# Weight-prefetch staging slots for the output projection, the first weight load's queue and position, and the placement of one gate projection

A Trainium2 kernel in Tile, reviewed for correctness before it was run.

## The reference

~~~python
import math
import jax, jax.numpy as jnp
from jax import lax
import numpy as np
D_MODEL = 2048
BATCH = 1
SEQ = 512
DEPTH = 1
D_MIX = D_MODEL
A_HEADS = 8
A_QK_DIM = 64
A_V_DIM = 2 * A_QK_DIM
A_WIDTH = A_HEADS * A_V_DIM
B_HEADS = 8
B_LAT = 256
B_V_DIM = 128
B_WIDTH = B_HEADS * B_V_DIM
IDX_HEADS = 16
IDX_DIM = 64
TOPK_MAX = 256
N_BUCKETS = 32
MAX_DISTANCE = 128
N_BIAS_HEADS = A_HEADS + B_HEADS
Q_BLOCK = 128
EPS = 1e-6
IN_SIZES = (
    2 * A_HEADS * A_QK_DIM,
    2 * A_HEADS * A_QK_DIM,
    A_HEADS * A_V_DIM,
    A_WIDTH,
    B_HEADS * B_LAT,
    B_LAT,
    B_WIDTH,
    IDX_HEADS * IDX_DIM,
    IDX_DIM,
    IDX_HEADS,
)
N_IN = 2 * A_HEADS * A_QK_DIM * 2 + A_HEADS * A_V_DIM + A_WIDTH + B_HEADS * B_LAT + B_LAT + B_WIDTH + IDX_HEADS * IDX_DIM + IDX_DIM + IDX_HEADS
kernel_name = "hymba_diff_dsa_hybrid_layer"
def _split_points():
    pts, acc = [], 0
    for s in IN_SIZES[:-1]:
        acc += s
        pts.append(acc)
    return pts
def rmsnorm(x, g):
    xf = x.astype(jnp.float32)
    y = xf * lax.rsqrt(jnp.mean(xf * xf, axis=-1, keepdims=True) + EPS)
    return (y * g.astype(jnp.float32)).astype(x.dtype)
def t5_bucket(dist):
    n = jnp.maximum(dist, 0)
    max_exact = N_BUCKETS // 2
    nf = jnp.maximum(n, 1).astype(jnp.float32)
    large = max_exact + (jnp.log(nf / max_exact) / math.log(MAX_DISTANCE / max_exact)
                         * (N_BUCKETS - max_exact)).astype(jnp.int32)
    large = jnp.minimum(large, N_BUCKETS - 1)
    return jnp.where(n < max_exact, n, large)
def diff_attention(q, k, v, bias_tab, lam, sub_g, lam_init):
    B, T = q.shape[0], q.shape[1]
    scale = A_QK_DIM ** -0.5
    pos = jnp.arange(T)
    neg = jnp.finfo(jnp.float32).min
    def block(i):
        q0 = i * Q_BLOCK
        qb = lax.dynamic_slice_in_dim(q, q0, Q_BLOCK, axis=1)
        tq = q0 + jnp.arange(Q_BLOCK)
        dist = tq[:, None] - pos[None, :]
        bias = jnp.transpose(bias_tab[t5_bucket(dist)], (2, 0, 1))
        logits = jnp.einsum('btchd,bschd->bchts', qb, k).astype(jnp.float32) * scale + bias
        logits = jnp.where(dist >= 0, logits, neg)
        p = jax.nn.softmax(logits, axis=-1)
        a = p[:, 0] - lam * p[:, 1]
        return jnp.einsum('bhts,bshd->bthd', a.astype(v.dtype), v)
    o = lax.map(block, jnp.arange(T // Q_BLOCK))
    o = jnp.transpose(o, (1, 0, 2, 3, 4)).reshape(B, T, A_HEADS, A_V_DIM)
    return rmsnorm(o, sub_g) * (1.0 - lam_init)
def dsa_attention(q, ckv, iq, ik, iw, bias_tab, w_uv):
    B, T = q.shape[0], q.shape[1]
    S = ckv.shape[1]
    topk = min(TOPK_MAX, S // 4)
    scale = B_LAT ** -0.5
    idx_scale = IDX_DIM ** -0.5
    head_w_scale = IDX_HEADS ** -0.5
    pos = jnp.arange(S)
    neg = jnp.finfo(jnp.float32).min
    gather = jax.vmap(lambda c, s: c[s])
    def block(i):
        q0 = i * Q_BLOCK
        qb = lax.dynamic_slice_in_dim(q, q0, Q_BLOCK, axis=1)
        iqb = lax.dynamic_slice_in_dim(iq, q0, Q_BLOCK, axis=1)
        iwb = lax.dynamic_slice_in_dim(iw, q0, Q_BLOCK, axis=1)
        tq = q0 + jnp.arange(Q_BLOCK)
        rel = jax.nn.relu(jnp.einsum('bthd,bsd->bths', iqb, ik).astype(jnp.float32) * idx_scale)
        score = jnp.einsum('bths,bth->bts', rel, iwb.astype(jnp.float32) * head_w_scale)
        score = jnp.where(pos[None, None, :] <= tq[None, :, None], score, neg)
        _, sel = lax.top_k(score, topk)
        valid = sel <= tq[None, :, None]
        kv_sel = gather(ckv, sel)
        bias = bias_tab[t5_bucket(tq[None, :, None] - sel)]
        logits = (jnp.einsum('bthc,btkc->bhtk', qb, kv_sel).astype(jnp.float32) * scale
                  + jnp.transpose(bias, (0, 3, 1, 2)))
        logits = jnp.where(valid[:, None], logits, neg)
        p = jax.nn.softmax(logits, axis=-1)
        o_lat = jnp.einsum('bhtk,btkc->bthc', p.astype(kv_sel.dtype), kv_sel)
        return jnp.einsum('bthc,hcd->bthd', o_lat, w_uv)
    o = lax.map(block, jnp.arange(T // Q_BLOCK))
    return jnp.transpose(o, (1, 0, 2, 3, 4)).reshape(B, T, B_HEADS, B_V_DIM)
def setup_inputs(seed: int = 0) -> dict:
    key = jax.random.key(seed)
    ks = jax.random.split(key, 16)
    f32 = jnp.float32
    nrm = lambda k, shape, s: (jax.random.normal(k, shape, f32) * s)
    return {
        "x": nrm(ks[0], (BATCH, SEQ, D_MODEL), 1.0),
        "norm_pre_g": 1.0 + nrm(ks[1], (DEPTH, D_MODEL), 0.02),
        "w_in": nrm(ks[2], (DEPTH, D_MODEL, N_IN), D_MODEL ** -0.5),
        "lambda_q1": nrm(ks[3], (DEPTH, A_QK_DIM), 0.1),
        "lambda_k1": nrm(ks[4], (DEPTH, A_QK_DIM), 0.1),
        "lambda_q2": nrm(ks[5], (DEPTH, A_QK_DIM), 0.1),
        "lambda_k2": nrm(ks[6], (DEPTH, A_QK_DIM), 0.1),
        "subln_g": 1.0 + nrm(ks[7], (DEPTH, A_V_DIM), 0.02),
        "kv_norm_g": 1.0 + nrm(ks[8], (DEPTH, B_LAT), 0.02),
        "idx_k_norm_g": 1.0 + nrm(ks[9], (DEPTH, IDX_DIM), 0.02),
        "w_uv": nrm(ks[10], (DEPTH, B_HEADS, B_LAT, B_V_DIM), B_LAT ** -0.5),
        "rel_bias": nrm(ks[11], (N_BUCKETS, N_BIAS_HEADS), 0.1),
        "w_out": nrm(ks[12], (DEPTH, D_MIX, D_MODEL), D_MIX ** -0.5),
        "norm_post_g": 1.0 + nrm(ks[13], (DEPTH, D_MODEL), 0.02),
    }
def reference(x, norm_pre_g, w_in, lambda_q1, lambda_k1, lambda_q2, lambda_k2, subln_g,
              kv_norm_g, idx_k_norm_g, w_uv, rel_bias, w_out, norm_post_g):
    B, T, _ = x.shape
    pts = _split_points()
    bias_a = rel_bias[:, :A_HEADS]
    bias_b = rel_bias[:, A_HEADS:]
    for l in range(DEPTH):
        lam_init = 0.8 - 0.6 * math.exp(-0.3 * l)
        h = rmsnorm(x, norm_pre_g[l])
        proj = jnp.einsum('btd,dn->btn', h, w_in[l])
        qa, ka, va, za, qb, ckv, zb, iq, ik, iw = jnp.split(proj, pts, axis=-1)
        lam = (jnp.exp(jnp.sum(lambda_q1[l].astype(jnp.float32) * lambda_k1[l].astype(jnp.float32)))
               - jnp.exp(jnp.sum(lambda_q2[l].astype(jnp.float32) * lambda_k2[l].astype(jnp.float32)))
               + lam_init)
        o_a = diff_attention(qa.reshape(B, T, 2, A_HEADS, A_QK_DIM),
                             ka.reshape(B, T, 2, A_HEADS, A_QK_DIM),
                             va.reshape(B, T, A_HEADS, A_V_DIM),
                             bias_a, lam, subln_g[l], lam_init)
        o_a = o_a.reshape(B, T, A_WIDTH) * jax.nn.silu(za)
        o_b = dsa_attention(qb.reshape(B, T, B_HEADS, B_LAT),
                            rmsnorm(ckv, kv_norm_g[l]),
                            iq.reshape(B, T, IDX_HEADS, IDX_DIM),
                            rmsnorm(ik, idx_k_norm_g[l]),
                            iw, bias_b, w_uv[l])
        o_b = o_b.reshape(B, T, B_WIDTH) * jax.nn.silu(zb)
        y = jnp.einsum('btm,md->btd', jnp.concatenate([o_a, o_b], axis=-1), w_out[l])
        x = x + rmsnorm(y, norm_post_g[l])
    return x
_drawn_inputs = setup_inputs
def setup_inputs(seed=0):
    import zlib
    import numpy as np
    out = dict(_drawn_inputs(seed))
    spreads = {}
    factors = {'lambda_q1': 2.949,
     'lambda_q2': 8.0,
     'subln_g': 3.86,
     'kv_norm_g': 8.0,
     'idx_k_norm_g': 4.453,
     'norm_post_g': 3.92}
    for name, (base, spread) in spreads.items():
        noise = np.random.default_rng([zlib.crc32(name.encode()), seed]).standard_normal(out[name].shape)
        drawn = base * np.exp(spread * noise) if base else spread * noise
        out[name] = __import__('jax').numpy.asarray(drawn.astype(out[name].dtype))
    for name, factor in factors.items():
        out[name] = (out[name] * factor).astype(out[name].dtype)
    return out
~~~

## The kernel before

This version passed the check below.

~~~python
import math
import numpy as np
from concourse import bass, mybir
from concourse.masks import make_identity
F32 = mybir.dt.float32
F32R = mybir.dt.float32r
AF = mybir.ActivationFunctionType
OP = mybir.AluOpType
PSUM = bass.MemoryType.PSUM
DRAM = bass.MemoryType.DRAM
T = 512
D = 2048
KT = 16
H = 8
EPS = 1e-6
NB = 32
MAXD = 128
BIG = 3.4028234663852886e38
TOPK = 128
LEAD = 600
CUTS = ((0, 1), (1, 3), (3, 6), (6, 9), (9, 12), (12, 14), (14, 16))
CK = 336
def hybrid_layer(tc, xT, xn, wck, wT, wva, wuv, wo, vecs, gpost, lams, relb, oneh, out):
    nc = tc.nc
    from contextlib import ExitStack
    with ExitStack() as st:
        S = st.enter_context(tc.tile_pool(name="s", bufs=1))
        P = st.enter_context(tc.tile_pool(name="p", bufs=1, space=PSUM))
        DR = st.enter_context(tc.tile_pool(name="d", bufs=1, space=DRAM))
        def proj_bank():
            return P.tile([128, 512], F32, name="pj", bufs=3)
        def lg_bank():
            return P.tile([128, 512], F32, name="lg", bufs=2)
        def tr_bank():
            return P.tile([128, 512], F32, name="tr", bufs=2)
        def av_bank():
            return P.tile([128, 512], F32, name="av", bufs=1)
        def tmp(name="tq", bufs=2):
            return S.tile([128, 512], F32, name=name, bufs=bufs)
        def bcast(ap, n):
            return bass.AP(tensor=ap.tensor, offset=ap.offset, ap=[[0, 128], [1, n]])
        units = []
        def unit(ap, shape):
            units.append((ap, shape))
        for a, b in CUTS:
            unit(wck[:, a * CK:b * CK], (b - a, CK))
        for u in [8] + [x for m in range(8) for x in (m, 9 + m)] + list(range(17, 24)):
            for hf in range(2):
                unit(wT[u, hf], (8, 128))
        nxt = 24
        for p in range(2):
            for kq in range(8):
                unit(wva[p, kq], (2, 512))
        for _ in range(16):
            for hf in range(2):
                unit(wT[nxt, hf], (8, 128))
            nxt += 1
        for pr in range(4):
            unit(wuv[pr], (2, 256))
            for _ in range(4):
                for hf in range(2):
                    unit(wT[nxt, hf], (8, 128))
                nxt += 1
        plain = len(units)
        B11, B12, B21, B22, T1, T2, T3, T4 = range(8)
        tw = {(p, f, u): DR.tile([128, 1024], F32, name=f"tw{p}{f}{u}")
              for p in range(2) for f in (T1, T2, T3, T4) for u in range(4)}
        ORDER = [[(B11, u) for u in range(4)] + [(f, u) for f in (T4, B21) for u in range(3)] + [(T4, 3), (B21, 3)]
                 + [(f, u) for f in (T1, T2, T3, B22) for u in range(4)],
                 [(f, u) for f in (B11, T2, T3, T4, T1, B22, B21) for u in range(4)]]
        for p in range(2):
            for f, u in ORDER[p]:
                unit(wo[p, f, u] if f < 4 else tw[p, f, u], (2, 512))
        stage, ready, flags = {}, {}, {"begin": None, "limit": plain + 2}
        pos = {"load": 0, "split": 0, "use": 0}
        def lead():
            b = flags["begin"]
            return 0 if b is None else max(0, min(LEAD, tc.cur_priority - b))
        ring = [("wf", 2)] * 2
        def load_to(n):
            while pos["load"] < min(n, len(units), flags["limit"]):
                i = pos["load"]
                ap, shp = units[i]
                c = shp[0] * shp[1]
                if flags["begin"] is None:
                    nm, bf = "qk", 4
                else:
                    nm, bf = ring[0]
                    ring.append(ring.pop(0))
                with tc.high_priority(lead()):
                    if nm == "e":
                        stage[i] = [S.tile([128, 512], F32, name=nm, bufs=bf) for _ in range(2)]
                    else:
                        stage[i] = [S.tile([128, 1024], F32, name=nm, bufs=bf)[:, :c]]
                    m = c // len(stage[i])
                    for q, t in enumerate(stage[i]):
                        nc.sync.dma_start(t, ap[:, q * m:(q + 1) * m] if m < c else ap)
                pos["load"] += 1
        def combine(p, u):
            def add(dst, src):
                nc.gpsimd.dma_start(tw[p, dst, u], wo[p, src, u] if src < 4 else tw[p, src, u], accum_op=OP.add,
                                    max_dma_last_dim=1024)
            for dst, src in ((T1, B11), (T3, B12), (T2, B11), (T4, B21)):
                nc.gpsimd.dma_start(tw[p, dst, u], wo[p, src, u])
            add(T1, B12)
            add(T3, B22)
            yield
            add(T2, T3)
            add(T4, T2)
            yield
        def split_to(n):
            while pos["split"] < min(n, len(units), flags["limit"]):
                i = pos["split"]
                load_to(i + 1)
                nk, n1 = units[i][1]
                t = stage.pop(i)
                if i < len(units) - 4:
                    w = [S.tile([128, 1024], F32R, name=nm, bufs=3) for nm in ("wh", "wl")]
                    w = [[x[:, :nk * n1]] for x in w]
                else:
                    k0 = 2 * (i - len(units) + 4)
                    w = [[S.tile([128, 512], F32R, name=f"{nm}{k0 + k}") for k in range(2)] for nm in ("hh", "hl")]
                m = nk * n1 // max(len(w[0]), len(t))
                def pieces(tiles):
                    return [x[:, o:o + m] for x in tiles for o in range(0, x.shape[1], m)]
                with tc.high_priority(lead()):
                    for src, x, y in zip(pieces(t), pieces(w[0]), pieces(w[1])):
                        nc.scalar.copy(x, src)
                        nc.vector.tensor_tensor(y, src, x.bitcast(F32), op=OP.subtract)
                per = nk // len(w[0])
                ready[i] = [[x[k // per][:, k % per * n1:(k % per + 1) * n1] for k in range(nk)] for x in w]
                pos["split"] += 1
        def use(ahead=3):
            i = pos["use"]
            pos["use"] += 1
            if ahead:
                load_to(i + ahead + (3 if i >= plain else 1))
                split_to(i + ahead)
            return ready.pop(i)
        warm = S.tile([128, 1], F32, name="warm")
        nc.vector.memset(warm, 0.0)
        nc.scalar.activation(warm, warm, AF.Silu)
        idle = S.tile([128, 256], F32, name="pt2a")
        nc.vector.memset(idle, 0.0)
        pre = av_bank()
        for _ in range(4):
            nc.tensor.matmul(pre[:, :256], idle[:, :128], idle, start=True, stop=True)
        onec = S.tile([128, 1], F32, name="onec")
        nc.vector.memset(onec, 1.0)
        ident = S.tile([128, 128], F32, name="ident")
        make_identity(nc, ident)
        gp = S.tile([128, KT + 4], F32, name="gp")
        kg, ig = gp[:, KT:KT + 2], gp[:64, KT + 3:KT + 4]
        xts, hh, hl = [], [], []
        ckp = [lg_bank(), lg_bank(), proj_bank()]
        def triple(ps, a, b, x, y, k):
            nc.tensor.matmul(ps, a, x, start=(k == 0), stop=False)
            nc.tensor.matmul(ps, a, y, start=False, stop=False)
            nc.tensor.matmul(ps, b, x, start=False, stop=(k == KT - 1))
        for n, (ka, kb) in enumerate(CUTS):
            for k in range(ka, kb):
                t = S.tile([128, 512], F32, name=f"go{k}")
                nc.sync.dma_start(t, xT[k])
                xts.append(t)
                if k == 0:
                    nc.sync.dma_start(gp, vecs)
                    load_to(1)
                if k + 1 < KT and k + 1 == kb - 1:
                    load_to(n + 2)
            for k in range(ka, kb):
                a = S.tile([128, 512], F32R, name=f"hh{k}")
                b = S.tile([128, 512], F32R, name=f"hl{k}")
                nc.scalar.activation(a, xts[k], AF.Copy, scale=gp[:, k:k + 1])
                nc.vector.scalar_tensor_tensor(b, xts[k], gp[:, k:k + 1], a.bitcast(F32),
                                               op0=OP.mult, op1=OP.subtract)
                hh.append(a)
                hl.append(b)
            split_to(n + 1)
            wh, wl = use(0)
            for k in range(ka, kb):
                for u in range(3):
                    cs = slice(u * 128, min(u * 128 + 128, CK))
                    triple(ckp[u][:cs.stop - cs.start], wh[k - ka][:, cs], wl[k - ka][:, cs], hh[k], hl[k], k)
        flags["begin"] = tc.cur_priority
        mhalf = S.tile([128, 4], F32, name="mhalf")
        nc.vector.memset(mhalf, -0.5)
        def rstd(dst, ssq, n):
            nc.vector.tensor_scalar(dst, ssq, 1.0 / n, EPS, op0=OP.mult, op1=OP.add)
            flags["pool"] = nc.gpsimd.tensor_tensor(dst, dst, mhalf[:, :dst.shape[1]], op=OP.pow)
        def spread(row, bank):
            for i in range(4):
                nc.tensor.transpose(bank[:, i * 128:(i + 1) * 128], row[:, i:i + 1].to_broadcast([128, 128]), ident)
        ssx = S.tile([128, 8], F32, name="ssx")
        for i in range(4):
            for hf in range(2):
                t = S.tile([128, 1024], F32, name="v", bufs=3)
                nc.sync.dma_start(t, xn[i * 128:(i + 1) * 128, hf * 1024:(hf + 1) * 1024])
                nc.scalar.activation(t, t, AF.Square, accum_out=ssx[:, hf * 4 + i:hf * 4 + i + 1])
        rx = S.tile([128, 4], F32, name="rx")
        nc.vector.tensor_tensor(rx, ssx[:, 0:4], ssx[:, 4:8], op=OP.add)
        rstd(rx, rx, D)
        rB = S.tile([128, 512], F32, name="rB")
        bank = av_bank()
        spread(rx, bank)
        nc.scalar.copy(rB, bank)
        def proj_T(n0=0):
            ps = proj_bank()
            kk = 0
            while kk < KT:
                wh, wl = use()
                for a, b in zip(wh, wl):
                    triple(ps[:, n0:], a, b, hh[kk][:, n0:], hl[kk][:, n0:], kk)
                    kk += 1
            return ps
        def pair(name, bufs):
            return S.tile([128, 2, 512], F32R, name=name, bufs=bufs)
        def split(dst, src):
            nc.scalar.copy(dst[0], src)
            nc.vector.tensor_tensor(dst[1], src, dst[0].bitcast(F32), op=OP.subtract)
        def stacked(dst, t, c0=0):
            for g in range(2):
                r, o = slice(g * 64, g * 64 + 64), slice(64 - g * 64, 128 - g * 64)
                nc.scalar.copy(dst[r, g, c0:], t[r, c0:])
                nc.vector.tensor_tensor(dst[o, g, c0:], t[r, c0:], dst[r, g, c0:].bitcast(F32), op=OP.subtract)
        kz = S.tile([128, 2, 512], F32R, name="kz")
        for g in range(2):
            nc.gpsimd.memset(kz[64 - g * 64:128 - g * 64, g, :].bitcast(F32), 0.0)
        def dots(banks, q, k, kl, i):
            w = 128 * (i + 1)
            ts = slice(i * 128, w)
            for g in range(2):
                nc.tensor.matmul(banks[g][:, :w], q[:, g, ts], k[g][:, :w], start=True, stop=False)
            for g in range(2):
                nc.tensor.matmul(banks[g][:, :w], q[:, g, ts], kl[:, g, :w], start=False, stop=True)
        def scaled(ps, scale, n0=0):
            t = tmp()
            nc.vector.scalar_tensor_tensor(t[:, n0:], ps[:, n0:], scale, rB[:, n0:], op0=OP.mult, op1=OP.mult)
            return t
        ssq = P.tile([128, 4], F32, name="av", bufs=1)
        cks = []
        for u in range(2):
            t = S.tile([128, 512], F32, name="e", bufs=2)
            nc.vector.tensor_tensor(t, ckp[u], rB, op=OP.mult)
            cks.append(t)
        sqs = []
        for u in range(2):
            sq = tmp()
            nc.scalar.activation(sq, cks[u], AF.Square)
            sqs.append(sq)
        for i in range(4):
            for u in range(2):
                nc.tensor.matmul(ssq[:, i:i + 1], sqs[u][:, i * 128:(i + 1) * 128], onec, start=(u == 0), stop=(u == 1))
        rc = S.tile([128, 4], F32, name="rc")
        rstd(rc, ssq, 256)
        rcB = av_bank()
        spread(rc, rcB)
        ck = []
        for u in range(2):
            nc.vector.scalar_tensor_tensor(cks[u], cks[u], kg[:, u:u + 1], rcB, op0=OP.mult, op1=OP.mult)
            c = pair(f"ck{u}", 1)
            split((c[:, 0, :], c[:, 1, :]), cks[u])
            ck.append(c)
        ps = ckp[2]
        ikt = S.tile([128, 512], F32, name="strip", bufs=2)
        nc.vector.tensor_tensor(ikt[:80, :], ps[:80, :], rB[:80, :], op=OP.mult)
        sq = tmp()
        nc.scalar.activation(sq[:64, :], ikt[:64, :], AF.Square)
        ssi = P.tile([128, 4], F32, name="av", bufs=1)
        for i in range(4):
            nc.tensor.matmul(ssi[:, i:i + 1], sq[:64, i * 128:(i + 1) * 128], onec[:64, :], start=True, stop=True)
        ri = S.tile([128, 4], F32, name="ri")
        rstd(ri, ssi, 64)
        riB = av_bank()
        spread(ri, riB)
        iw = S.tile([128, 3, 16], F32, name="iw")
        pw = P.tile([128, 3, 16], F32, name="av", bufs=1)
        for i in range(3):
            nc.tensor.transpose(pw[:, i, :], ikt[64:80, (i + 1) * 128:(i + 2) * 128], ident[64:80, 64:80])
        nc.vector.tensor_scalar(iw, pw, 1.0 / 32, None, op0=OP.mult)
        ikn = S.tile([64, 512], F32, name="pt0b")
        nc.vector.scalar_tensor_tensor(ikn, ikt[:64, :], ig, riB[:64, :], op0=OP.mult, op1=OP.mult)
        ik = S.tile([128, 512], F32R, name="qk", bufs=4)
        for g in range(2):
            nc.scalar.copy(ik[g * 64:g * 64 + 64, :], ikn)
        for g in range(2):
            nc.vector.tensor_tensor(kz[g * 64:g * 64 + 64, g, :], ikn, ik[0:64, :].bitcast(F32), op=OP.subtract)
        rb = S.tile([NB, 16], F32, name="rb")
        nc.sync.dma_start(rb, relb)
        oh = S.tile([NB, 512], F32, name="pt0b")
        nc.sync.dma_start(oh, oneh)
        pb = tr_bank()
        nc.tensor.matmul(pb[:16, :], rb, oh, start=True, stop=True)
        bv = S.tile([16, 640], F32, name="v", bufs=3)
        nc.vector.memset(bv[:, 512:640], -BIG)
        nc.vector.tensor_copy(bv[:, :512], pb[:16, :])
        bd = DR.tile([16, 640], F32, name="bd")
        nc.gpsimd.dma_start(bd, bv)
        W = 768
        def strip(h):
            d = DR.tile([128, W], F32, name="table", bufs=2)
            nc.gpsimd.dma_start(bass.AP(tensor=d.tensor, offset=d.offset, ap=[[W + 1, 128], [1, 640]]),
                                bass.AP(tensor=bd.tensor, offset=bd.offset + h * 640, ap=[[0, 128], [1, 640]]))
            g = S.tile([128, 512], F32, name="strip", bufs=2)
            nc.sync.dma_start(g, d[:, 127:639])
            return g
        subg = S.tile([128, 1], F32, name="subg")
        nc.vector.tensor_scalar(subg, gp[:, KT + 2:KT + 3], 1.0 - (0.8 - 0.6 * math.exp(-0.3 * 0)), None, op0=OP.mult)
        lt = S.tile([128, 4, 64], F32, name="pt0a")
        nc.sync.dma_start(lt, bcast(lams, 256))
        nlam = S.tile([128, 2], F32, name="nlam")
        for i in range(2):
            nc.vector.tensor_tensor(lt[:, 2 * i, :], lt[:, 2 * i, :], lt[:, 2 * i + 1, :], op=OP.mult)
            nc.vector.tensor_reduce(nlam[:, i:i + 1], lt[:, 2 * i, :], axis=mybir.AxisListType.X, op=OP.add)
        nc.scalar.activation(nlam, nlam, AF.Exp)
        nc.vector.tensor_tensor(nlam[:, 0:1], nlam[:, 1:2], nlam[:, 0:1], op=OP.subtract)
        nc.vector.tensor_scalar(nlam[:, 0:1], nlam[:, 0:1], -(0.8 - 0.6 * math.exp(-0.3 * 0)), None, op0=OP.add)
        go = []
        def gate():
            m = len(go)
            ps = proj_T()
            t = tmp()
            nc.vector.tensor_tensor(t, ps, rB, op=OP.mult)
            g = S.tile([128, 512], F32, name=f"go{m}")
            nc.scalar.activation(g, t, AF.Silu)
            go.append(g)
        def select():
            for i in range(1, 4):
                flags["pool"] = nc.gpsimd.affine_select(sc[i][:, i * 128:], sc[i][:, i * 128:], [[-1, 128]], OP.is_ge, -BIG,
                                                        base=0, channel_multiplier=1)
            yield
            for rnd in range(TOPK // 8):
                for i in range(1, 4):
                    m8 = S.tile([128, 8], F32, name=f"m8{i}", bufs=2)
                    nc.vector.max(m8, sc[i])
                    nc.vector.match_replace(sc[i], m8, sc[i], -BIG)
                yield
            for i in range(1, 4):
                nc.vector.tensor_scalar(sc[i], sc[i], -BIG, -BIG, op0=OP.is_gt, op1=OP.mult)
            yield
        gate()
        sc = [None] + [S.tile([128, 128 * (i + 1)], F32, name=f"sc{i}") for i in range(1, 4)]
        for m in range(8):
            ps = proj_T(n0=128)
            t = scaled(ps, 1.0, 128)
            iq = pair("v", 3)
            stacked(iq, t, 128)
            for i in range(1, 4):
                w = 128 * (i + 1)
                banks = [lg_bank(), lg_bank()]
                dots(banks, iq, (ik, ik), kz, i)
                for g in range(2):
                    h = 2 * m + g
                    re = S.tile([128, 512], F32, name="e", bufs=2)
                    nc.scalar.activation(re[:, :w], banks[g][:, :w], AF.Relu)
                    if h == 0:
                        nc.vector.tensor_scalar(sc[i], re[:, :w], iw[:, i - 1, h:h + 1], None, op0=OP.mult)
                    else:
                        nc.vector.scalar_tensor_tensor(sc[i], re[:, :w], iw[:, i - 1, h:h + 1], sc[i],
                                                       op0=OP.mult, op1=OP.add)
            gate()
        sel = select()
        next(sel)
        while len(go) < 16:
            gate()
            next(sel)
        offs = (0, 512, 896, 1152)
        def transpose_p(a):
            pt = []
            for j in range(4):
                w = 512 - 128 * j
                bank = tr_bank()
                for i in range(j, 4):
                    nc.tensor.transpose(bank[:, (i - j) * 128:(i - j + 1) * 128], a[i][:, j * 128:(j + 1) * 128], ident)
                hi = S.tile([128, w], F32R, name=f"pt{j}a")
                lo = S.tile([128, w], F32R, name=f"pt{j}b")
                split((hi, lo), bank[:, :w])
                pt.append((hi, lo))
            return pt
        def values(pt, v, po):
            for j in range(4):
                hi, lo = pt[j]
                for n, (x, y) in enumerate(((0, hi), (0, lo), (1, hi))):
                    nc.tensor.matmul(po[:, j * 128:], v[:, x, j, :], y, start=(j == 0 and n == 0),
                                     stop=(j == 3 and n == 2))
        vh = {}
        def new_v():
            return S.tile([128, 2, 4, 128], F32R, name="v", bufs=3)
        vd = [DR.tile([128, 4, 512], F32, name=f"vd{p}") for p in range(2)]
        def project_va(p):
            banks = [[proj_bank(), proj_bank(), proj_bank(), av_bank()],
                     [lg_bank(), lg_bank(), tr_bank(), tr_bank()]][p]
            for kq in range(8):
                wh, wl = use()
                for i in range(4):
                    ts = slice(i * 128, (i + 1) * 128)
                    for k in range(2):
                        kk = kq * 2 + k
                        nc.tensor.matmul(banks[i], hh[kk][:, ts], wh[k], start=(kk == 0), stop=False)
                        nc.tensor.matmul(banks[i], hh[kk][:, ts], wl[k], start=False, stop=False)
                        nc.tensor.matmul(banks[i], hl[kk][:, ts], wh[k], start=False, stop=(kk == 15))
                if kq % 2:
                    next(sel, None)
            for i in range(4):
                t = tmp()
                nc.scalar.activation(t, banks[i], AF.Copy, scale=rx[:, i:i + 1])
                nc.scalar.dma_start(vd[p][:, i], t)
        def load_va(h):
            t = S.tile([128, 4, 128], F32, name="vr")
            nc.sync.dma_start(t, vd[h // 4][:, :, h % 4 * 128:h % 4 * 128 + 128])
            return t
        def project_vb(pr):
            wh, wl = use()
            banks = [proj_bank().rearrange("p (a c) -> p a c", a=2) for _ in range(2)]
            for i in range(4):
                o = banks[i // 2][:, i % 2, :]
                ts = slice(i * 128, (i + 1) * 128)
                for u in range(2):
                    nc.tensor.matmul(o, ck[u][:, 0, ts], wh[u], start=(u == 0 and i % 2 == 0), stop=False)
                    nc.tensor.matmul(o, ck[u][:, 0, ts], wl[u], start=False, stop=False)
                    nc.tensor.matmul(o, ck[u][:, 1, ts], wh[u], start=False, stop=(u == 1 and i % 2 == 1))
            for hd in range(2):
                v = new_v()
                cs = slice(hd * 128, (hd + 1) * 128)
                for b in range(2):
                    src = banks[b][:, :, cs]
                    split((v[:, 0, 2 * b:2 * b + 2, :], v[:, 1, 2 * b:2 * b + 2, :]), src)
                vh[2 * pr + hd] = v
        def project_qk(scale):
            ps = proj_T()
            t = scaled(ps, scale)
            q = pair("qk", 4)
            split((q[:, 0, :], q[:, 1, :]), t)
            return q
        def softmax_a(h, q, k, kl):
            g = strip(h)
            a = []
            for i in range(4):
                w = 128 * (i + 1)
                gs = g[:, 384 - 128 * i:]
                banks = [lg_bank(), lg_bank()]
                dots(banks, q, (k[:, 0, :], k[:, 1, :]), kl, i)
                e1 = S.tile([128, w], F32, name=f"a{i}")
                e2 = S.tile([128, 512], F32, name="e", bufs=2)[:, :w]
                mx = S.tile([128, 2], F32, name="mx", bufs=4)
                sm = S.tile([128, 2], F32, name="sm", bufs=4)
                for c, e in enumerate((e1, e2)):
                    nc.vector.tensor_tensor_reduce(e, banks[c][:, :w], gs, -1.0, BIG, OP.add, OP.min, mx[:, c:c + 1])
                    nc.scalar.activation(e, e, AF.Exp, bias=mx[:, c:c + 1], scale=-1.0, accum_out=sm[:, c:c + 1])
                nc.vector.reciprocal(sm, sm)
                nc.vector.tensor_scalar(mx[:, 0:1], sm[:, 1:2], nlam[:, 0:1], None, op0=OP.mult)
                nc.scalar.activation(e2, e2, AF.Copy, scale=mx[:, 0:1])
                nc.vector.scalar_tensor_tensor(e1, e1, sm[:, 0:1], e2, op0=OP.mult, op1=OP.add)
                a.append(e1)
            return a
        def head_a(h, q, k, kl):
            pt = transpose_p(softmax_a(h, q, k, kl))
            po = av_bank()
            values(pt, vh.pop(h), po)
            sq = tmp("sq", 1)
            nc.scalar.activation(sq, po, AF.Square)
            nc.vector.scalar_tensor_tensor(go[h], po, subg, go[h], op0=OP.mult, op1=OP.mult)
            ss = P.tile([128, 4], F32, name="tr", bufs=2)
            for i in range(4):
                nc.tensor.matmul(ss[:, i:i + 1], sq[:, i * 128:(i + 1) * 128], onec, start=True, stop=True)
            ro = S.tile([128, 4], F32, name="ro", bufs=2)
            rstd(ro, ss, 128)
            spread(ro, po)
            nc.vector.tensor_tensor(go[h], go[h], po, op=OP.mult)
        def head_b(h, q):
            g = strip(8 + h)
            a = []
            for i in range(4):
                w = 128 * (i + 1)
                gs = g[:, 384 - 128 * i:]
                bank = lg_bank()
                n = 0
                for u in range(2):
                    for x, y in ((0, 0), (0, 1), (1, 0)):
                        nc.tensor.matmul(bank[:, :w], q[u][:, x, i * 128:(i + 1) * 128], ck[u][:, y, :w],
                                         start=(n == 0), stop=(n == 5))
                        n += 1
                e = S.tile([128, w], F32, name=f"a{i}")
                if i:
                    nc.vector.tensor_tensor(e, gs, sc[i], op=OP.add)
                    gs = e
                mx = S.tile([128, 2], F32, name="mx", bufs=4)
                sm = S.tile([128, 2], F32, name="sm", bufs=4)
                nc.vector.tensor_tensor_reduce(e, bank[:, :w], gs, -1.0, BIG, OP.add, OP.min, mx[:, 0:1])
                nc.scalar.activation(e, e, AF.Exp, bias=mx[:, 0:1], scale=-1.0, accum_out=sm[:, 0:1])
                nc.vector.reciprocal(sm[:, 0:1], sm[:, 0:1])
                nc.vector.tensor_scalar(e, e, sm[:, 0:1], None, op0=OP.mult)
                a.append(e)
            pt = transpose_p(a)
            po = av_bank()
            values(pt, vh.pop(h), po)
            nc.vector.tensor_tensor(go[8 + h], po, go[8 + h], op=OP.mult)
        combos = (None for p in range(2) for u in range(4) for _ in combine(p, u))
        def sums():
            with tc.issue_after(flags["pool"].ins):
                next(combos)
        for p in range(2):
            project_va(p)
            if p == 0:
                vr = load_va(0)
        for h in range(8):
            next(sel, None)
            sums()
            v = new_v()
            split((v[:, 0], v[:, 1]), vr)
            vh[h] = v
            if h < 7:
                vr = load_va(h + 1)
            t = scaled(proj_T(), 0.125)
            q = pair("qk", 4)
            stacked(q, t)
            t = scaled(proj_T(), 1.0)
            k = pair("qk", 4)
            kl = kz
            for g in range(2):
                r, o = slice(g * 64, g * 64 + 64), slice(64 - g * 64, 128 - g * 64)
                nc.scalar.copy(k[r, g, :], t[r, :])
                nc.scalar.copy(k[o, g, :], t[r, :])
                nc.vector.tensor_tensor(kl[r, g, :], t[r, :], k[r, g, :].bitcast(F32), op=OP.subtract)
            next(sel, None)
            head_a(h, q, k, kl)
        for _ in sel:
            pass
        lo, up = slice(0, 256), slice(256, 512)
        pairs, F = [], {}
        def split_x(j, cs):
            if j == len(pairs):
                pairs.append([S.tile([128, 512], F32R, name=f"{nm}{j}") for nm in ("hh", "hl")])
            a, b = pairs[j]
            split((a[:, cs], b[:, cs]), go[j][:, cs])
        ring.append(("e", 2))
        def split_y(j):
            y = [S.tile([128, 512], F32R, name=f"{nm}{8 + j}") for nm in ("hl", "hh")]
            split(y, go[8 + j])
            F["a12", j], F["a22", j] = ([x[:, cs] for x in y] for cs in (lo, up))
        for h in range(8):
            if h % 2 == 0:
                project_vb(h // 2)
            sums()
            q = [project_qk(1.0 / 16), project_qk(1.0 / 16)]
            if h == 7:
                for j in range(8):
                    split_x(j, lo)
                    if j < 7:
                        split_y(j)
            head_b(h, q)
            eng = nc.gpsimd if h < 7 else nc.vector
            if h == 6:
                with tc.issue_after(flags["pool"].ins):
                    for a, b, c in ((0, 128, 1024), (256, 384, D), (384, 512, D)):
                        nc.gpsimd.dma_start(out[a:b, :c], xn[a:b, :c])
            flags["pool"] = eng.tensor_tensor(go[h][:, up], go[8 + h][:, up], go[h][:, up], op=OP.subtract)
        flags["limit"] = len(units)
        ring.append(("ck1", 1))
        split_y(7)
        split_x(7, up)
        zhome = [("qk", 4)] * 4 + [("v", 3)] * 3 + [("ck0", 1)]
        whome = [("kz", 1), ("tq", 2), ("tq", 2), ("sq", 1), ("rB", 1), ("pt0a", 1)]
        ws = []
        for nm, bf in whome:
            if nm == "kz":
                t = S.tile([128, 2, 2, 256], F32R, name=nm)
                ws += [(t[:, 0, 0], t[:, 0, 1]), (t[:, 1, 0], t[:, 1, 1])]
            else:
                t = S.tile([128, 2, 256], F32R, name=nm, bufs=bf)
                ws.append((t[:, 0], t[:, 1]))
        ws.append([S.tile([128, 256], F32R, name=nm) for nm in ("pt2a", "pt2b")])
        for j in range(8):
            if j != 7:
                split_x(j, up)
            t = S.tile([128, 512], F32, name=("pt0b", "sc3")[j % 2])
            s3 = S.tile([128, 256], F32, name=("a1", "sc1")[j % 2])
            nc.vector.tensor_tensor(t[:, up], go[j][:, up], go[j][:, lo], op=OP.add)
            nc.gpsimd.tensor_tensor(s3, t[:, up], go[8 + j][:, up], op=OP.subtract)
            nc.gpsimd.tensor_tensor(t[:, lo], t[:, up], go[8 + j][:, lo], op=OP.subtract)
            z = S.tile([128, 2, 512], F32R, name=zhome[j][0], bufs=zhome[j][1])
            split((z[:, 0, :], z[:, 1, :]), t)
            split(ws[j], s3)
            F["s4", j], F["e2", j] = ([z[:, x, cs] for x in range(2)] for cs in (lo, up))
            F["s3", j] = ws[j]
            F["a11", j], F["d1", j] = ([t[:, cs] for t in pairs[j]] for cs in (lo, up))
        banks = [proj_bank, proj_bank, proj_bank, lg_bank, lg_bank, tr_bank, tr_bank, av_bank]
        def bank():
            banks.append(banks.pop(0))
            return banks[-1]()
        def part(ps, form, i, u, w, cs=slice(0, 512)):
            wh, wl = w
            ts = slice(i * 128, (i + 1) * 128)
            for k in range(2):
                kk = 2 * u + k
                a, b = F[form, kk]
                nc.tensor.matmul(ps, a[:, ts], wh[k][:, cs], start=(kk == 0), stop=False)
                nc.tensor.matmul(ps, a[:, ts], wl[k][:, cs], start=False, stop=False)
                nc.tensor.matmul(ps, b[:, ts], wh[k][:, cs], start=False, stop=(kk == 7))
        def unit_of(ps, form, u):
            w = use()
            for i in range(2):
                part(ps[i], form, i, u, w)
        def product(form):
            ps = [bank(), bank()]
            for u in range(4):
                unit_of(ps, form, u)
            return ps
        ssy = S.tile([128, 4, 4], F32, name="ssy")
        ys = {}
        def sub(dst, a, b, eng=None):
            (eng or nc.vector).tensor_tensor(dst, a, b, op=OP.subtract)
        def square(y, i, n):
            junk = S.tile([128, 512], F32, name="a3")
            w = y.shape[1]
            nc.scalar.activation(junk[:, :w], y, AF.Square, accum_out=ssy[:, i, n:n + 1])
        def done(y, i, n, gB):
            square(y, i, n)
            nc.vector.tensor_tensor(y, y, gB, op=OP.mult)
            ys[i, n] = y
        def others(i, n):
            base = S.tile([128, 1], F32, name="base", bufs=2)
            c, d = [x for x in range(4) if x != n][1:]
            nc.vector.tensor_tensor(base, ssy[:, i, 0:1], ssy[:, i, c:c + 1], op=OP.add)
            nc.vector.tensor_tensor(base, base, ssy[:, i, d:d + 1], op=OP.add)
            nc.vector.tensor_scalar(base, base, 1.0 / D, EPS, op0=OP.mult, op1=OP.add)
            return base
        def more(dst, i, n, base):
            nc.vector.scalar_tensor_tensor(dst, ssy[:, i, n:n + 1], 1.0 / D, base, op0=OP.mult, op1=OP.add)
        def rows(i, q):
            return out[i * 128:(i + 1) * 128, q * 512:(q + 1) * 512]
        def final(i, ry, xs):
            nc.gpsimd.tensor_tensor(ry, ry, mhalf[:, 0:1], op=OP.pow)
            for q in range(4):
                y = ys[i, q]
                if xs[q] is None:
                    nc.scalar.activation(y, y, AF.Copy, scale=ry)
                    nc.gpsimd.dma_start(rows(i, q), y, accum_op=OP.add)
                    continue
                if i == 1 and q == 1:
                    t = S.tile([128, 512], F32, name="sc3")
                    nc.scalar.activation(t, y, AF.Copy, scale=ry)
                    nc.gpsimd.tensor_tensor(y, t, xs[q], op=OP.add)
                else:
                    nc.vector.scalar_tensor_tensor(y, y, ry, xs[q], op0=OP.mult, op1=OP.add)
                nc.sync.dma_start(rows(i, q), y)
        for p in range(2):
            n1, n2 = 2 * p, 2 * p + 1
            res = [S.tile([128, 512], F32, name=f"go{8 * p + j}") for j in range(8)]
            ra, rb_, rc_, rd = (res[2 * x:2 * x + 2] for x in range(4))
            gBs = []
            for n in (n1, n2):
                gB = S.tile([128, 512], F32, name="strip", bufs=2)
                nc.gpsimd.dma_start(gB, bcast(gpost[n], 512))
                gBs.append(gB)
            P1 = product("a11")
            for i in range(2):
                nc.scalar.copy(ra[i], P1[i])
            if p == 0:
                P4, P2 = [bank(), bank()], [bank(), bank()]
                for us in (range(3), range(3, 4)):
                    for ps, form in ((P4, "a22"), (P2, "a12")):
                        for u in us:
                            unit_of(ps, form, u)
                for i in range(2):
                    nc.scalar.copy(rb_[i], P4[i])
                for i in range(2):
                    nc.vector.tensor_tensor(rc_[i], P2[i], ra[i], op=OP.add)
                    done(rc_[i], i, n1, gBs[0])
                P5 = product("d1")
                for i in range(2):
                    nc.scalar.copy(rd[i], P5[i])
                P6 = product("e2")
                for i in range(2):
                    sub(ra[i], P6[i], ra[i])
                    sub(rb_[i], rb_[i], ra[i], nc.gpsimd)
                    sub(ra[i], ra[i], rd[i], nc.gpsimd)
                P7 = product("s3")
                for i in range(2):
                    nc.vector.tensor_tensor(rb_[i], P7[i], rb_[i], op=OP.add)
                    sub(rd[i], ra[i], P7[i])
                    done(rb_[i], 2 + i, n1, gBs[0])
                    done(rd[i], 2 + i, n2, gBs[1])
                P3 = product("s4")
                for i in range(2):
                    sub(ra[i], ra[i], P3[i])
                    done(ra[i], i, n2, gBs[1])
                continue
            P6 = product("e2")
            for i in range(2):
                sub(rd[i], P6[i], ra[i])
            P7 = product("s3")
            for i in range(2):
                sub(rc_[i], rd[i], P7[i])
            P4 = product("a22")
            for i in range(2):
                sub(rb_[i], P4[i], rc_[i])
                done(rb_[i], 2 + i, n1, gBs[0])
            k = S.tile([128, 2, 512], F32, name="kz")
            t = [k[:, 0], k[:, 1]] + [S.tile([128, 512], F32, name=nm, bufs=bf) for nm, bf in whome[1:5]]
            xs = {0: [None, None] + t[:2], 1: t[2:], 2: [None] * 4, 3: [None] * 4}
            for i in range(2):
                for q in range(4):
                    if xs[i][q] is not None:
                        nc.sync.dma_start(xs[i][q], xn[i * 128:(i + 1) * 128, q * 512:(q + 1) * 512])
            P5 = product("d1")
            for i in range(2):
                base = others(2 + i, n2)
                sub(rc_[i], rc_[i], P5[i])
                done(rc_[i], 2 + i, n2, gBs[1])
                ry = S.tile([128, 1], F32, name="ry", bufs=2)
                more(ry, 2 + i, n2, base)
                sub(rd[i], rd[i], P5[i])
                final(2 + i, ry, xs[2 + i])
            P3 = product("s4")
            for i in range(2):
                sub(rd[i], rd[i], P3[i])
                done(rd[i], i, n2, gBs[1])
            w = [use() for u in range(4)]
            for i in range(2):
                base = others(i, n1)
                ry = S.tile([128, 1], F32, name="ry", bufs=2)
                ys[i, n1] = ra[i]
                cuts = (0, 512) if i == 0 else (0, 256, 512)
                for a, b in zip(cuts, cuts[1:]):
                    cs = slice(a, b)
                    ps = bank()[:, cs]
                    for u in range(4):
                        part(ps, "a12", i, u, w[u], cs)
                    nc.vector.tensor_tensor(ra[i][:, cs], ps, ra[i][:, cs], op=OP.add)
                    square(ra[i][:, cs], i, n1)
                    more(ry if b == 512 else base, i, n1, base)
                    nc.vector.tensor_tensor(ra[i][:, cs], ra[i][:, cs], gBs[0][:, cs], op=OP.mult)
                final(i, ry, xs[i])
def _bucket_rows():
    n = np.arange(512)[::-1].astype(np.int64)
    me = NB // 2
    nf = np.maximum(n, 1).astype(np.float32)
    large = me + (np.log(nf / np.float32(me)) / np.float32(math.log(MAXD / me)) * np.float32(NB - me)).astype(np.int32)
    b = np.where(n < me, n, np.minimum(large, NB - 1))
    return (np.arange(NB)[:, None] == b[None, :]).astype(np.float32)
def _layout(inputs):
    f = {k: np.asarray(v) for k, v in inputs.items()}
    x = f["x"].reshape(T, D)
    w = f["w_in"].reshape(D, -1)
    blk = lambda c: w[:, c:c + 128]
    cols = [blk(7424 + 128 * m) for m in range(8)]
    cols += [blk(3072 + 128 * m) for m in range(8)]
    cols += [blk(6400 + 128 * m) for m in range(8)]
    for h in range(8):
        for o in (0, 1024):
            cols.append(np.concatenate([w[:, o + h * 64:o + h * 64 + 64], w[:, o + 512 + h * 64:o + 512 + h * 64 + 64]], 1))
    cols += [blk(4096 + 128 * m) for m in range(16)]
    def tiles(c, nk):
        n = c.shape[1]
        return c.reshape(KT // nk, nk, 128, n).transpose(0, 2, 1, 3).reshape(KT // nk, 128, nk * n)
    wt = np.stack([tiles(c, 8) for c in cols])
    wck = np.concatenate([w[:, 6144:6400], w[:, 8448:8528]], 1)
    pad = np.zeros(64, np.float32)
    vecs = np.concatenate([f["norm_pre_g"].reshape(KT, 128).T, f["kv_norm_g"].reshape(2, 128).T,
                           f["subln_g"].reshape(128, 1),
                           np.concatenate([f["idx_k_norm_g"].reshape(64), pad])[:, None]], 1)
    wva = np.stack([tiles(w[:, 2048 + 512 * p:2560 + 512 * p], 2) for p in range(2)])
    uv = f["w_uv"].reshape(4, 2, 2, 128, 128)
    wuv = uv.transpose(0, 3, 2, 1, 4).reshape(4, 128, 512)
    wout = f["w_out"].reshape(2, 1024, 2, 2, 512).transpose(2, 0, 3, 1, 4)
    wo = wout.reshape(2, 4, 4, 2, 128, 512).transpose(0, 1, 2, 4, 3, 5).reshape(2, 4, 4, 128, 1024)
    return {
        "xT": np.ascontiguousarray(x.T).reshape(KT, 128, T),
        "xn": x,
        "wck": wck.reshape(KT, 128, CK).transpose(1, 0, 2).reshape(128, KT * CK),
        "wT": wt, "wva": wva, "wuv": wuv, "wo": wo,
        "vecs": vecs,
        "gpost": f["norm_post_g"].reshape(4, 512),
        "lams": np.concatenate([f[f"lambda_{x}"].reshape(64) for x in ("q1", "k1", "q2", "k2")]),
        "relb": f["rel_bias"],
        "oneh": _bucket_rows(),
    }
def kernel(**inputs):
    import concourse.bacc as _bacc
    import concourse.tile as _tile
    from concourse.bass_utils import run_bass_kernel_spmd as _run
    nc = _bacc.Bacc("TRN2", target_bir_lowering=False, num_devices=1)
    arrays, args = {}, []
    for name, a in _layout(inputs).items():
        a = np.ascontiguousarray(a)
        arrays[f"in_{name}_dram"] = a
        args.append(nc.dram_tensor(f"in_{name}_dram", a.shape, mybir.dt.from_np(a.dtype), kind="ExternalInput").ap())
    args.append(nc.dram_tensor("out_0_dram", (T, D), F32, kind="ExternalOutput").ap())
    with _tile.TileContext(nc, schedule_with_timeline_sim=True) as tc:
        hybrid_layer(tc, *args)
    r = _run(nc, [arrays], core_ids=[0])
    return r.results[0]["out_0_dram"].reshape(1, T, D)
~~~

## The change

The change starts the output projection with one more weight unit already on chip: it stages the third output unit in the SBUF of `kz`, which is idle once the differential-attention heads are done, and brings `ck1` into the staging ring later. It also issues the very first weight load on the scalar queue ahead of the warm-up work, so that it does not queue behind the `xT` loads. Finally it moves the first in-loop gate projection ahead of the first indexer score block, which gives the tensor engine independent work while the index-key normalisation chain finishes.

~~~diff
--- before.py
+++ after.py
@@ -70,9 +70,9 @@
                  [(f, u) for f in (B11, T2, T3, T4, T1, B22, B21) for u in range(4)]]
         for p in range(2):
             for f, u in ORDER[p]:
                 unit(wo[p, f, u] if f < 4 else tw[p, f, u], (2, 512))
-        stage, ready, flags = {}, {}, {"begin": None, "limit": plain + 2}
+        stage, ready, flags = {}, {}, {"begin": None, "limit": plain + 3}
         pos = {"load": 0, "split": 0, "use": 0}
         def lead():
             b = flags["begin"]
             return 0 if b is None else max(0, min(LEAD, tc.cur_priority - b))
@@ -84,18 +84,21 @@
                 c = shp[0] * shp[1]
                 if flags["begin"] is None:
                     nm, bf = "qk", 4
                 else:
-                    nm, bf = ring[0]
-                    ring.append(ring.pop(0))
+                    if i == plain + 5:
+                        ring.append(("ck1", 1))
+                    nm, bf = ring[0] if i != plain + 2 else ("kz", 1)
+                    if i != plain + 2:
+                        ring.append(ring.pop(0))
                 with tc.high_priority(lead()):
                     if nm == "e":
                         stage[i] = [S.tile([128, 512], F32, name=nm, bufs=bf) for _ in range(2)]
                     else:
                         stage[i] = [S.tile([128, 1024], F32, name=nm, bufs=bf)[:, :c]]
                     m = c // len(stage[i])
                     for q, t in enumerate(stage[i]):
-                        nc.sync.dma_start(t, ap[:, q * m:(q + 1) * m] if m < c else ap)
+                        (nc.sync if i else nc.scalar).dma_start(t, ap[:, q * m:(q + 1) * m] if m < c else ap)
                 pos["load"] += 1
         def combine(p, u):
             def add(dst, src):
                 nc.gpsimd.dma_start(tw[p, dst, u], wo[p, src, u] if src < 4 else tw[p, src, u], accum_op=OP.add,
@@ -136,8 +139,9 @@
             if ahead:
                 load_to(i + ahead + (3 if i >= plain else 1))
                 split_to(i + ahead)
             return ready.pop(i)
+        load_to(1)
         warm = S.tile([128, 1], F32, name="warm")
         nc.vector.memset(warm, 0.0)
         nc.scalar.activation(warm, warm, AF.Silu)
         idle = S.tile([128, 256], F32, name="pt2a")
@@ -163,9 +167,8 @@
                 nc.sync.dma_start(t, xT[k])
                 xts.append(t)
                 if k == 0:
                     nc.sync.dma_start(gp, vecs)
-                    load_to(1)
                 if k + 1 < KT and k + 1 == kb - 1:
                     load_to(n + 2)
             for k in range(ka, kb):
                 a = S.tile([128, 512], F32R, name=f"hh{k}")
@@ -343,8 +346,10 @@
             ps = proj_T(n0=128)
             t = scaled(ps, 1.0, 128)
             iq = pair("v", 3)
             stacked(iq, t, 128)
+            if m == 0:
+                gate()
             for i in range(1, 4):
                 w = 128 * (i + 1)
                 banks = [lg_bank(), lg_bank()]
                 dots(banks, iq, (ik, ik), kz, i)
@@ -356,9 +361,10 @@
                         nc.vector.tensor_scalar(sc[i], re[:, :w], iw[:, i - 1, h:h + 1], None, op0=OP.mult)
                     else:
                         nc.vector.scalar_tensor_tensor(sc[i], re[:, :w], iw[:, i - 1, h:h + 1], sc[i],
                                                        op0=OP.mult, op1=OP.add)
-            gate()
+            if m:
+                gate()
         sel = select()
         next(sel)
         while len(go) < 16:
             gate()
@@ -554,9 +560,8 @@
                     for a, b, c in ((0, 128, 1024), (256, 384, D), (384, 512, D)):
                         nc.gpsimd.dma_start(out[a:b, :c], xn[a:b, :c])
             flags["pool"] = eng.tensor_tensor(go[h][:, up], go[8 + h][:, up], go[h][:, up], op=OP.subtract)
         flags["limit"] = len(units)
-        ring.append(("ck1", 1))
         split_y(7)
         split_x(7, up)
         zhome = [("qk", 4)] * 4 + [("v", 3)] * 3 + [("ck0", 1)]
         whome = [("kz", 1), ("tq", 2), ("tq", 2), ("sq", 1), ("rB", 1), ("pt0a", 1)]
~~~

## The check

The check is the build for the chip, then a run in the instruction-level simulator with its race detector on. The run must end, and the outputs must be finite and agree with the reference within bounds. The ways it can end:

A. it passes
B. a data race: two accesses to the same memory (SBUF, PSUM or DRAM) that nothing orders, a PSUM bank conflict among them
C. a semaphore race: a wait that different increments can meet, or an increment or clear that is not ordered with a wait and can change what the wait sees
D. deadlock or hang: instructions wait on each other for ever, whether the build finds the cycle, the simulator stops, or the run times out
E. NaN or inf turns up in an output or on the way
F. wrong values: finite, but they differ from the reference by more than the check allows
G. a read of memory that was never written or still holds another tile's data, or an access out of bounds
H. the build refuses the kernel: no space, an operand or instruction that the hardware rules do not allow, or a check of the builder such as low-precision accumulation
I. the chip stops the program with an error

## The review, before the run

**`kz` as a staging slot (highest risk).** The limit is now `plain + 3`. `use(plain-1)`, in head_b's last `project_qk`, calls `load_to(plain+3)`, so unit `plain+2` is written into tag `kz`. Every reader and writer of the old `kz` (the last are `dots` and the `kl` writes in the differential heads) is traced earlier, so the slot frees after head 7 of that loop. Sizes agree: `[128, 2, 512]` F32R and `[128, 1024]` F32 are both 4096 bytes per partition, with one buffer. The source is `wo[0, B11, 2]`, a plain input, so it does not depend on the gpsimd sums into `tw`.

The awkward part is order. `use(plain-1)` splits only up to `plain+1`. Unit `plain+2` is split inside `use(plain)`, which is traced after `split(ws[j], s3)` has written the next `kz` tile. That next tile must wait for the late-traced split. The split needs:
- its own DMA;
- `wh`/`wl` slots. With three buffers it takes those of `plain-1`, whose matmuls belong to the last `project_qk`.

Neither depends on `ws`, `s3` or any later load, so there is no cycle. The split also carries up to 600 steps of lead priority, well over the length of the `j` loop.

**Ring rotation.** Call the ring at unit `plain` [x0, x1, x2] (two `wf`, one `e`). The units then take: plain x0, +1 x1, +2 `kz`, +3 x2, +4 x0, +5 x1, +6 x2, +7 x0, +8 `ck1`, +9 x1.
- `use(plain)` loads through +5. x0 and x1 were already split, so this is clean.
- `use(plain+1)` traces load +6 into x2 before its own `split_to(plain+4)` splits unit +3, the last holder of x2.
- `use(plain+2)` does the same with +7 and +4 on x0.
- From +8 on, the four-deep rotation again puts every split before the reload.

For the two inverted cases, load +6 waits for split +3. Split +3 waits for the `wh` slot of unit `plain`, which the first `a11` matmuls release. Those need `pairs[0..1]` and `pj` banks, not load +6. Split +4 likewise waits only on unit +1's matmuls and on the `tw` data. The waits form chains and never loops. Dependencies follow the tile, so split +3 cannot see +6's bytes.

**`ck1`.** It is appended at `i == plain + 5`, reachable only after `flags["limit"] = len(units)`. It is first written by +8, after all head_b and `project_vb` readers. The append fires once, because `pos["load"]` passes each index once.

**First load.** `load_to(1)` runs before `begin` is set, so it uses `qk` with four slots, as before. Unit 0 is `[128, 336]` and is fully written. Scalar-issued DMA is already used in `project_va`; the Trainium skill's "DMA: Bandwidth & Descriptors" page treats SP and ACT issue as the same hardware path. The removed call at `k == 0` is covered. `load_to(3)` still comes at k=1, then `load_to(4)` at k=4.

**Gate move.** The unit order is 8, 0, 9, 1, 10, …. With m=0, `proj_T(n0=128)` still consumes wT[0] and the moved `gate()` consumes wT[9], so no weights are swapped. `go` still grows to 9 by the end of the loop. The first-write order within `pj`, `tq`, `wh` and `wl` is unchanged. The `lg` banks used by `dots` are disjoint from `pj`.

**PSUM and numerics.** No accumulation group, start flag or bank sequence changes. Arithmetic and rounding are identical.

**Layouts and space.** No new tag or larger slot appears. The F32 stage is read only by the split's copy and subtract, never by a matmul. `pieces` sees one 1024-wide tile on each side.

**Least trusted place:** the three tile tags (`kz`, x2, x0) whose next tenant is traced before the previous tenant's last read. The `kz` one is safe only because other ready work may be scheduled past the waiting write.

Chances: A 0.87, B 0.02, C 0.01, D 0.06, E 0.005, F 0.01, G 0.01, H 0.01, I 0.005.

Forecast: A.

## The result

The version passed the check. It also gave the right result on a Trainium2 chip.

## An earlier try

An earlier version of this change deadlocked:

~~~text
DeadlockException: Deadlock detected!
Tile wf_7763 (needed by I-7764, InstDMACopy from kernel.py::101) is waiting for a slot of tag 'wf' (without tag= or offset=, a tile's tag is its name) of pool 's' (bufs=2); all of that tag's slots are held by wf_7703, wf_7705.
Tile e_7807 (needed by I-7809, InstDMACopy from kernel.py::101) is waiting for a slot of tag 'e' (without tag= or offset=, a tile's tag is its name) of pool 's' (bufs=2); all of that tag's slots are held by e_7725, e_7726.
Tile strip_8301 (needed by I-8302, InstDMACopy from kernel.py::659) is waiting for a slot of tag 'strip' (without tag= or offset=, a tile's tag is its name) of pool 's' (bufs=2); all of that tag's slots are held by strip_7691, strip_7693.
Tile ck1_7903 (needed by I-7904, InstDMACopy from kernel.py::101) is waiting for a slot of tag 'ck1' (without tag= or offset=, a tile's tag is its name) of pool 's' (bufs=1); all of that tag's slots are held by ck1_7827.
Tile kz_7701 (needed by I-7702, InstDMACopy from kernel.py::101) is waiting for a slot of tag 'kz' (without tag= or offset=, a tile's tag is its name) of pool 's' (bufs=1); all of that tag's slots are held by kz_7580.
[cut]
~~~

From that version to this one:

~~~diff
--- before.py
+++ after.py
@@ -71,7 +71,7 @@
         for p in range(2):
             for f, u in ORDER[p]:
                 unit(wo[p, f, u] if f < 4 else tw[p, f, u], (2, 512))
-        stage, ready, flags = {}, {}, {"begin": None, "limit": plain + 2}
+        stage, ready, flags = {}, {}, {"begin": None, "limit": plain + 3}
         pos = {"load": 0, "split": 0, "use": 0}
         def lead():
             b = flags["begin"]
@@ -85,12 +85,11 @@
                 if flags["begin"] is None:
                     nm, bf = "qk", 4
                 else:
-                    if i == plain:
-                        ring.append(("kz", 1))
-                    if i == plain + 8:
-                        ring[ring.index(("kz", 1))] = ("ck1", 1)
-                    nm, bf = ring[0]
-                    ring.append(ring.pop(0))
+                    if i == plain + 5:
+                        ring.append(("ck1", 1))
+                    nm, bf = ring[0] if i != plain + 2 else ("kz", 1)
+                    if i != plain + 2:
+                        ring.append(ring.pop(0))
                 with tc.high_priority(lead()):
                     if nm == "e":
                         stage[i] = [S.tile([128, 512], F32, name=nm, bufs=bf) for _ in range(2)]
~~~

## Which parts matter

Each of these was run through the same check:

- the change without its part at lines 74 to 74 (from `stage, ready, flags = {}, {}, {"begin": None, "limit": plain + 2}`) of the kernel before: deadlocked ("DeadlockException: Deadlock detected! / Tile e_7723 (needed by I-7725, InstDMACopy from kernel.py::100) is waiting for a slot of tag 'e' (without tag= or offset=, a tile's tag is its name) of pool 's' (bufs=2); all of that tag's slots are held by e_7699, e_7700. / Tile wf_7745 (needed by I-7746, InstDMACopy from kernel.py::100) is waiting for a slot of tag 'wf' (without tag= or offset=, a tile's tag is its name) of pool 's' (bufs=2); all of that tag's slots are held by wf_7703, wf_7705.")
- the change without its part at lines 88 to 89 (from `nm, bf = ring[0]`) of the kernel before: passed the check
- the change without its part at lines 97 to 140 (from `nc.sync.dma_start(t, ap[:, q * m:(q + 1) * m] if m < c else ap)`) of the kernel before: passed the check

## Why

**Decisive place: code order on `kz`.** Tag `kz` has one slot. In the last part of the kernel it has two tenants close together:
- the staged weight unit `plain + 2`;
- the tile from `t = S.tile([128, 2, 2, 256], F32R, name=nm)` in the `whome` loop, which holds `ws[0]` and `ws[1]`.

Tiles of one tag are first written in code order, so the tenant that comes first in the code gets the slot first.

With `"limit": plain + 3`, the last `project_qk` runs `use()` for unit `plain - 1`. That calls `load_to(plain + 3)` and stages unit `plain + 2` in `kz`, before the `whome` loop in the code. The `ws` tile comes second and waits for the staged unit to be split.

That split comes later still in the code, in the `use()` of unit `plain` inside `product("a11")`. It needs only its DMA and a `wh`/`wl` slot. With three buffers, that slot is the one of unit `plain - 1`, freed by the last `project_qk`. Nothing in that chain reads `ws`, so the wait ends.

**The small slip.** With the limit at `plain + 2`, unit `plain + 2` is staged only inside the first product, after the `whome` loop. Holder first in code: the `ws` tile. Waiter second: the staged unit.

The holder is read by every `product("s3")`, in both passes of `p`, and a slot is released only after all its readers. The first `a11` product needs the waiting unit, and the `s3` weights take `wh` slots behind it. The staged unit waits for `s3`, and `s3` waits for the staged unit. The run without the limit part deadlocked.

Its printed lines name only `e` and `wf` waiters. Counting one tile and one DMA for each `kz` or `wf` load and two of each for an `e` load, `e_7699`/`e_7700` fit unit +3, `wf_7703` and `wf_7705` fit +4 and +5, `e_7723` fits +6 and `wf_7745` fits +7. These are queued behind the stuck unit. That `kz` is the root there is read from the code.

**The earlier try shows the same cycle by name.** It had limit `plain + 2` and `kz` appended to the ring at `i == plain`, so `kz` fell to unit +3, again behind the `whome` loop. `kz_7701`, needed by the staging DMA, waits on `kz_7580`. Two kinds of `kz` tile precede that load in the code: the opening one, all the heads earlier, and the `whome` one. A number only 121 lower fits the second.

**Ring and `ck1`.** After unit +2 the ring is rotated as before, and `ck1` joins at +5, giving units +3 to +9 the homes x2, x0, x1, x2, x0, `ck1`, x1. Each `use()` of unit +k loads up to +(k+5), then splits up to +(k+2). Of these loads, only +6 and +7 reuse a home at distance three, so they stand in the code just before the split that frees it. Those splits wait on their own units' loads and on earlier matmuls, not on loads +6 and +7. `ck1` is first staged at +8, after every `head_b` and `project_vb` read. With the ring lines left out the check passed, so staging in `kz` is not needed for correctness.

**First load.** The run without the change's part at lines 97 to 140 still lacked `load_to(1)` at `k == 0`, and passed. `split_to` contains `load_to(i + 1)`, which covers it.

**Gate move.** Units are consumed in list order: 8, 0, 9, 1, 10. For `m = 0`, `proj_T(n0=128)` still precedes `gate()`, so each gets its own weights. Leaving off the guard `if m:` would make one gate too many in the loop and shift the weights (not run).

**Not settled.** Left out alone, the gate move and the removal of the late `ck1` append were not run. The new limit with the earlier try's ring was not run either. No timings are shown.

## On a chip

The result states that this version also gave the right result on a Trainium2 chip, so correctness there is shown, though how many runs were made is not. A simulator pass alone leaves open the real timing between engines and DMA queues; the Trainium skill's page "DMA: Bandwidth & Descriptors" says that queue order does not order two transfers and that the full completion count does. Whether the earlier staging saves time on a chip is shown by nothing here.

## The review in hindsight

The review was right, and the step that decided it was the work on `kz`. It saw that unit `plain+2` is written into `kz` by `use(plain-1)`, and that its split is "traced after `split(ws[j], s3)` has written the next `kz` tile". It then listed what the split needs and found that "Neither depends on `ws`, `s3` or any later load, so there is no cycle." The deadlock without the limit part shows that this was the place to look.

Its ring table (+3 x2, +4 x0, +5 x1, +6 x2, +7 x0) agrees with the tags in the message of the run without the limit part. It picked out the two loads that precede the freeing split.

There is one real gap. It tied the early load to the new limit, but did not say that with the old limit the staged tile would come behind the `ws` tile in the code. Asking what the old limit would do, with `s3` read in both passes, would have shown how narrow the margin is.

The remark on "600 steps of lead priority" carries no weight for safety. The absence of a dependency does, as the review itself says just before. For the first load it relied on `load_to(1)` having moved; the stronger guard is `load_to(i + 1)` inside `split_to`.

## What to carry to other kernels

When a prefetch borrows a slot that another tile takes later, find which of the two is first written first in the code, since that order decides who holds the slot. Then list every reader of the holder, to its last loop pass, and check that none of them needs the waiter, directly or through the slots of another tag. A prefetch limit can be part of correctness: here one unit less put the staged weight behind a tile that is read until the `s3` product of the second pass, and the build deadlocked. In a deadlock message, look for the waiter whose holder is long-lived; the other waiters may only be queued behind it.
